# A change to a kernel

A Trainium2 kernel in Tile. Each change is traced through the code before it is run; then its result is given, and at the end why.

## The inputs

From the reference program:

~~~python
D_MODEL = 1024
BATCH = 1
SEQ = 512
DEPTH = 2
CHUNK = 64
EPS = 1e-6
NEG_INF = -1e30
N_BRANCH = 3
BR_WIDTH = 512
SGU_BLOCK = 128
SGU_GROUPS = 8
SGU_GROUP_DIM = BR_WIDTH // SGU_GROUPS
MLA_HEADS = 8
MLA_NOPE = 64
MLA_ROPE = 32
MLA_V = 64
MLA_QK = MLA_NOPE + MLA_ROPE
MLA_Q_RANK = 256
MLA_KV_RANK = 128
ROPE_BASE = 10000.0
Q_BLOCK = 128
CA_HEADS = 8
CA_HEAD_DIM = BR_WIDTH // CA_HEADS
LEFT_CHUNKS = 8
BAND = (LEFT_CHUNKS + 1) * CHUNK
REL_CLIP = 128
IN_WIDTHS = (BR_WIDTH, BR_WIDTH, BR_WIDTH,
             MLA_Q_RANK, MLA_KV_RANK, MLA_ROPE, BR_WIDTH,
             BR_WIDTH, BR_WIDTH, BR_WIDTH, BR_WIDTH,
             N_BRANCH * D_MODEL)
D_IN = sum(IN_WIDTHS)
kernel_name = "hybrid_sgu_mla_chunkattn_streaming"
_drawn_inputs = setup_inputs
def setup_inputs(seed: int = 0) -> dict:
    key = jax.random.key(seed)
    ks = jax.random.split(key, 16)
    f32 = jnp.float32
    L, D = DEPTH, D_MODEL
    nrm = lambda k, shape, s: jax.random.normal(k, shape, f32) * s
    return {
        "x": jax.random.normal(ks[0], (BATCH, SEQ, D), f32),
        "w_in": nrm(ks[1], (L, D, D_IN), D ** -0.5),
        "pre_g": 1.0 + nrm(ks[2], (L, D), 0.1),
        "post_g": 1.0 + nrm(ks[3], (L, D), 0.1),
        "sgu_ln_g": 1.0 + nrm(ks[4], (L, BR_WIDTH), 0.1),
        "sgu_ln_b": nrm(ks[5], (L, BR_WIDTH), 0.02),
        "sgu_w": nrm(ks[6], (L, SGU_GROUPS, SGU_BLOCK, SGU_BLOCK), SGU_BLOCK ** -0.5),
        "sgu_b": 1.0 + nrm(ks[7], (L, SGU_GROUPS, SGU_BLOCK), 0.1),
        "mla_q_norm_g": 1.0 + nrm(ks[8], (L, MLA_Q_RANK), 0.1),
        "mla_kv_norm_g": 1.0 + nrm(ks[9], (L, MLA_KV_RANK), 0.1),
        "mla_w_uq": nrm(ks[10], (L, MLA_Q_RANK, MLA_HEADS * MLA_QK), MLA_Q_RANK ** -0.5),
        "mla_w_ukv": nrm(ks[11], (L, MLA_KV_RANK, MLA_HEADS * (MLA_NOPE + MLA_V)), MLA_KV_RANK ** -0.5),
        "ca_rel_bias": nrm(ks[12], (L, CA_HEADS, 2 * REL_CLIP + 1), 0.5),
        "w_branch": nrm(ks[13], (L, N_BRANCH, BR_WIDTH, D), BR_WIDTH ** -0.5),
        "gate_b": nrm(ks[14], (L, N_BRANCH, D), 0.1),
        "w_out": nrm(ks[15], (L, D, D), D ** -0.5),
    }
def setup_inputs(seed=0):
    import zlib
    import numpy as np
    out = dict(_drawn_inputs(seed))
    spreads = {}
    factors = {'sgu_ln_b': 4.672, 'mla_q_norm_g': 4.733, 'mla_kv_norm_g': 2.946}
    for name, (base, spread) in spreads.items():
        noise = np.random.default_rng([zlib.crc32(name.encode()), seed]).standard_normal(out[name].shape)
        drawn = base * np.exp(spread * noise) if base else spread * noise
        out[name] = __import__('jax').numpy.asarray(drawn.astype(out[name].dtype))
    for name, factor in factors.items():
        out[name] = (out[name] * factor).astype(out[name].dtype)
    return out
~~~

## The kernel

This version passes the check below. Parts that the changes do not touch are left out, as marked.

~~~python
from contextlib import ExitStack
import concourse.bass as bass
import concourse.tile as tile
from concourse import bass_utils, mybir
from concourse.masks import make_identity
from concourse._compat import with_exitstack
F32 = mybir.dt.float32
F32R = mybir.dt.float32r
AF = mybir.ActivationFunctionType
ALU = mybir.AluOpType
AX = mybir.AxisListType
PSUM = bass.MemoryType.PSUM
P = 128
L = 2
D = 1024
S = 512
KT = D // P
TB = S // P
BW = 512
BT = BW // P
H = 8
QK = 96
NOPE = 64
ROPE = 32
HALF = ROPE // 2
# ... lines 26 to 58 stand in the diff
    x1 = dr.tile([S, D], F32, name="x1")
    ZB = 3 * PTS + 2 * P
    g_.memset(PT_h[:, ZB:ZB + P].bitcast(F32), 0.0)
    g_.memset(PT_l[:, ZB:ZB + P].bitcast(F32), 0.0)
    cnt = [0]
    def split_w(src_ap, cols, pool=True):
        raw = wp.tile([P, 1024], F32, name="wraw", tag="wraw", bufs=3)
        nc.sync.dma_start(out=raw[:, :cols], in_=src_ap)
        hi = wp.tile([P, 1024], F32R, name="whi", tag="whi", bufs=4)
        lo = wp.tile([P, 1024], F32R, name="wlo", tag="wlo", bufs=4)
        s_.copy(out=hi[:, :cols], in_=raw[:, :cols])
        e = v_
        if pool:
            cnt[0] += 1
            e = g_ if cnt[0] % 2 == 0 else v_
        e.tensor_tensor(out=lo[:, :cols], in0=raw[:, :cols], in1=f32(hi[:, :cols]), op=ALU.subtract)
        return hi, lo
    def mm3(ps, lh, ll, rh, rl, start, stop):
        t_.matmul(out=ps, lhsT=lh, rhs=rh, start=start, stop=False)
        t_.matmul(out=ps, lhsT=lh, rhs=rl, start=False, stop=False)
        t_.matmul(out=ps, lhsT=ll, rhs=rh, start=False, stop=stop)
    def main():
# ... lines 81 to 129 stand in the diff
        ps = main()
        tbs = slice(tb * P, (tb + 1) * P)
        for j, (hi, lo) in enumerate(pieces):
            for kk in range(2):
                kt = 2 * j + kk
                mm3(ps[:, :n], A_h[:, kt, tbs], A_l[:, kt, tbs],
                    hi[:, kk * n:(kk + 1) * n], lo[:, kk * n:(kk + 1) * n], kt == 0, kt == KT - 1)
        return ps
    def fm_unit(src, done):
        hi, lo = split_w(src, 1024)
        ps = main()
        for kt in range(KT):
            mm3(ps, hi[:, kt * P:(kt + 1) * P], lo[:, kt * P:(kt + 1) * P],
                A_h[:, kt, :], A_l[:, kt, :], kt == 0, kt == KT - 1)
            if kt == KT // 2 - 1:
                yield 2.56
        done(ps)
        yield 2.56
# ... lines 148 to 162 stand in the diff
            ths = []
            def tanh(ps):
                th = tmp_t()
                s_.activation(out=th, in_=ps, func=AF.Tanh, scale=0.5,
                              bias=c["gbh"][:, i * KT + m:i * KT + m + 1])
                ths.append(th)
            yield from fm_unit(wgate[l, i * KT + m], tanh)
            th = ths[0]
            if m % 2 == 0:
                brw = split_w(wbr[l, i, m // 2], 1024)
            pb = main()
            o = (m % 2) * BW
            for kt in range(BT):
                mm3(pb, brw[0][:, o + kt * P:o + (kt + 1) * P], brw[1][:, o + kt * P:o + (kt + 1) * P],
                    ys[kt][0], ys[kt][1], kt == 0, kt == BT - 1)
            if i == 0:
                v_.scalar_tensor_tensor(out=mrg[:, m, :], in0=th, scalar=1.0, in1=pb, op0=ALU.add, op1=ALU.mult)
            else:
                v_.scalar_tensor_tensor(out=th, in0=th, scalar=1.0, in1=pb, op0=ALU.add, op1=ALU.mult)
# ... lines 182 to 190 stand in the diff
        for tb in range(TB):
            ps = tm_unit(pv, BW, tb)
            st = sm.tile([P, 6], F32, name="bst", tag="bst")
            v_.bn_stats(out=st, in_=ps)
            mv = sm.tile([P, 2], F32, name="bmv", tag="bmv")
            v_.bn_aggr(out=mv, in_=st)
            ve = sm.tile([P, 1], F32, name="bve", tag="bve")
            g_.tensor_scalar(out=ve, in0=mv[:, 1:2], scalar1=EPS, scalar2=None, op0=ALU.add)
            r = sm.tile([P, 1], F32, name="br", tag="br")
            g_.tensor_tensor(out=r, in0=ve, in1=mhalf[:, 0:1], op=ALU.pow)
            vn = tmp_t()
# ... lines 202 to 247 stand in the diff
    def ca_qk(l, kind, p, qk):
        hi, lo = qtile("qh"), qtile("ql")
        qk[(kind, p)] = (hi, lo)
        def done(ps):
            if kind == 0:
                s_.activation(out=hi, in_=ps, func=AF.Copy, scale=0.125)
                v_.scalar_tensor_tensor(out=lo, in0=ps, scalar=0.125, in1=f32(hi), op0=ALU.mult, op1=ALU.subtract)
            else:
                split_ps(hi, lo, ps)
# ... lines 257 to 263 stand in the diff
        nn = max(n, 256)
        ps = pss.tile([P, S], F32, name="ps_s", tag="ps_s")
        qs = slice(qb * P, (qb + 1) * P)
        mm3(ps[:, :nn], qh[:, qs], ql[:, qs], kh[:, :nn], kl[:, :nn], True, True)
        return ps, n
    def norm_p(pp, n, se):
        rc = sm.tile([P, 1], F32, name="rc", tag="rc")
        v_.reciprocal(out=rc, in_=se)
        v_.tensor_scalar(out=pp[:, :n], in0=pp[:, :n], scalar1=rc, scalar2=None, op0=ALU.mult)
    def turn_p(pp, qb):
        n = (qb + 1) * P
        pt = tpsum()
        for kb in range(qb + 1):
            t_.transpose(pt[:, kb * P:(kb + 1) * P], pp[:, kb * P:(kb + 1) * P], ident)
        src = pt[:, :n].rearrange("p (k q) -> p k q", k=qb + 1)
        def dst(T):
            b = T[:, qb * P:(qb + 1) * P]
            return bass.AP(b.tensor, b.offset, [list(b.ap[0]), [PTS, qb + 1], [1, P]])
        s_.copy(out=dst(PT_h), in_=src)
        v_.tensor_tensor(out=dst(PT_l), in0=src, in1=f32(dst(PT_h)), op=ALU.subtract)
    def av(h):
        po = pso.tile([P, S], F32, name="po", tag="po")
        for kb in range(TB):
            q0 = min(kb, 2) * P
            n = S - q0
            o = kb * PTS + q0
            lv = vt[:, kb, h * P:(h + 1) * P]
            t_.matmul(out=po[:, q0:], lhsT=lv, rhs=PT_h[:, o:o + n], start=kb == 0, stop=False)
            t_.matmul(out=po[:, q0:], lhsT=lv, rhs=PT_l[:, o:o + n], start=False, stop=kb == TB - 1)
        return po
    def add_halves(po, yo, j):
# ... lines 295 to 302 stand in the diff
        return y
    def split_v(tb, hs, ps_v, nh):
        dv = vt[:, tb, hs * P:(hs + nh) * P].rearrange("p (h s c) -> p h s c", s=2, c=64)
        s_.copy(out=dv[:, :, 0, :], in_=ps_v)
        v_.tensor_tensor(out=dv[:, :, 1, :], in0=ps_v, in1=f32(dv[:, :, 0, :]), op=ALU.subtract)
    def ca_v(l):
        pc = [split_w(wtm[l, 3, j], 1024, False) for j in range(4)]
        for tb in range(TB):
            ps = tm_unit(pc, BW, tb)
# ... lines 312 to 318 stand in the diff
    def ca_p(h, qb, q, k, bias):
        b0 = (h % 2) * 64
        bs = slice(b0, b0 + 64)
        ps, n = scores(q[0][bs], q[1][bs], k[0][bs], k[1][bs], qb)
        pp = p_t(qb)
        mx = sm.tile([P, 1], F32, name="mx", tag="mx")
        v_.tensor_tensor_reduce(out=pp[:, :n], in0=ps[:, :n], in1=bias[:, S - n:S], scale=1.0, scalar=-3e38,
                                op0=ALU.add, op1=ALU.max, accum_out=mx)
        nm = sm.tile([P, 1], F32, name="nm", tag="nm")
        g_.tensor_scalar(out=nm, in0=mx, scalar1=-1.0, scalar2=None, op0=ALU.mult)
        se = sm.tile([P, 1], F32, name="se", tag="se")
        s_.activation(out=pp[:, :n], in_=pp[:, :n], func=AF.Exp, bias=nm, accum_out=se)
        norm_p(pp, n, se)
        return pp
    def mla_p(qb, q, k):
        sc = QK ** -0.5
        ps, n = scores(q[0][0:QK], q[1][0:QK], k[0][0:QK], k[1][0:QK], qb)
        v_.memset(ps[0:64, n - 64:n], NEG)
        nm = sm.tile([P, 1], F32, name="nm", tag="nm")
        v_.tensor_reduce(out=nm, in_=ps[:, :n], axis=AX.X, op=ALU.max, negate=True)
        ns = sm.tile([P, 1], F32, name="mx", tag="mx")
        g_.tensor_scalar(out=ns, in0=nm, scalar1=sc, scalar2=None, op0=ALU.mult)
        pp = p_t(qb)
        se = sm.tile([P, 1], F32, name="se", tag="se")
        s_.activation(out=pp[:, :n], in_=ps[:, :n], func=AF.Exp, bias=ns, scale=sc, accum_out=se)
        norm_p(pp, n, se)
        return pp
    def rope(e, x1_, x2_, cs, sn, view):
        ts = [tmp_t(), tmp_t()]
        tv = [view(ts[i // 2][:, (i % 2) * 256:(i % 2) * 256 + 256]) for i in range(4)]
        e.tensor_tensor(out=tv[0], in0=x1_, in1=cs, op=ALU.mult)
        e.tensor_tensor(out=tv[1], in0=x2_, in1=sn, op=ALU.mult)
        e.tensor_tensor(out=tv[2], in0=x1_, in1=sn, op=ALU.mult)
# ... lines 352 to 358 stand in the diff
        for tb in range(TB):
            ps = tm_unit(pc, 416, tb)
            ss = sm.tile([P, 4], F32, name="ss", tag="ss")
            j = tmp_t()
# ... lines 363 to 370 stand in the diff
            yield 4.2
        rope(g_, krp[:, :, 0:HALF], krp[:, :, HALF:ROPE], cos, sin,
             lambda t: t[:, 0:64].rearrange("p (a b) -> p a b", b=HALF))
    def mla_c(c, st):
        ct = []
        for k in range(3):
# ... lines 377 to 383 stand in the diff
            ct.append(y)
            yield 0.3
        st["ct"] = ct
    def mla_up(l, hh, st):
        ct, krp = st["ct"], st["krp"]
        qh, ql = split_w(wuq[l, hh], 768, False)
        kh, kl = split_w(wukv[l, hh], 512, False)
        st["v", hh] = (kh, kl)
        st["k"] = []
        for tb in range(TB):
            tbs = slice(tb * P, (tb + 1) * P)
            ps = main()
            for kt in range(2):
                mm3(ps[:, 0:384], ct[kt][0][:, tbs], ct[kt][1][:, tbs],
                    qh[:, kt * 384:(kt + 1) * 384], ql[:, kt * 384:(kt + 1) * 384], kt == 0, kt == 1)
# ... lines 399 to 405 stand in the diff
            st["k"].append(kt_)
            yield 1.3
        qv = YT[:, :, 0:384].rearrange("p t (h c) -> p t h c", c=QK)
        sh = [P, TB, 4, HALF]
        rope(v_, qv[:, :, :, NOPE:NOPE + HALF], qv[:, :, :, NOPE + HALF:QK],
             cos.unsqueeze(2).broadcast_to(sh), sin.unsqueeze(2).broadcast_to(sh),
             lambda t: t.rearrange("p (a h b) -> p a h b", h=4, b=HALF))
    def mla_v(l, hh, st):
        ct = st["ct"]
        kh, kl = st["v", hh]
        for tb in range(TB):
            tbs = slice(tb * P, (tb + 1) * P)
            ps = main()
            mm3(ps[:, 0:256], ct[2][0][:, tbs], ct[2][1][:, tbs], kh[:, 256:512], kl[:, 256:512], True, True)
            split_v(tb, hh * 4, ps[:, 0:256].rearrange("p (h c) -> p h c", c=64), 4)
            yield 0.4
    def mla_qk(st, hl, which):
        src = st["k"] if which else [YT[:, tb, :] for tb in range(TB)]
        pt = tpsum()
        for tb in range(TB):
            t_.transpose(pt[0:QK, tb * P:(tb + 1) * P], src[tb][:, hl * QK:(hl + 1) * QK], ident)
        hi, lo = qtile("qh"), qtile("ql")
        split_ps(hi[0:QK], lo[0:QK], pt[0:QK])
        return hi, lo
    def run(gen):
        r = None
        for r in gen:
            pass
# ... lines 434 to 609 stand in the diff
    x = np.asarray(i['x'])
    w = np.asarray(i['w_in'])
    def tm(a, n):
        K = a.shape[1]
        return a.reshape(L, K // 256, 2, P, n).transpose(0, 1, 3, 2, 4).reshape(L, K // 256, P, 2 * n)
    def fm(a):
        K, M = a.shape[1:]
        return a.reshape(L, K // P, P, M // P, P).transpose(0, 3, 2, 1, 4).reshape(L, M // P, P, K)
    r = {'x': x.reshape(S, D)}
    r['wtm'] = np.stack([tm(w[:, :, a:a + 512], 512) for a in (512, 0, 1024, 3488)], 1)
    r['wqd'] = tm(w[:, :, 1536:1952], 416)
    r['wfm'] = fm(np.concatenate([w[:, :, a:a + 512] for a in (2464, 2976, 4000, 1952)], 2))
    r['wgate'] = fm(w[:, :, 4512:])
    uq = np.asarray(i['mla_w_uq'])
    r['wuq'] = np.stack([tm(uq[:, :, h * 384:(h + 1) * 384], 384)[:, 0] for h in range(2)], 1)
    ukv = np.asarray(i['mla_w_ukv'])
    r['wukv'] = ukv.reshape(L, P, 2, 4, 2, 64).transpose(0, 2, 1, 4, 3, 5).reshape(L, 2, P, 512)
    wb = np.asarray(i['w_branch'])
    r['wbr'] = wb.reshape(L, 3, BT, P, 4, 2, P).transpose(0, 1, 4, 3, 5, 2, 6).reshape(L, 3, 4, P, 1024)
    wo = np.asarray(i['w_out'])
# ... lines 630 to 649 stand in the diff
    import concourse.bacc as _bacc
    import concourse.tile as _tile
    from concourse import mybir as _mybir
    from concourse.bass_utils import run_bass_kernel_spmd as _run
    lay = _layout(inputs)
    nc = _bacc.Bacc("TRN2", target_bir_lowering=False, num_devices=1)
    arrays, args = {}, []
    for name in _INS:
        a = _np.ascontiguousarray(lay[name])
        arrays[f"in_{name}_dram"] = a
        args.append(nc.dram_tensor(f"in_{name}_dram", a.shape, _mybir.dt.from_np(a.dtype), kind="ExternalInput").ap())
    for i, (shape, dtype) in enumerate(_OUTS):
        dt = _mybir.dt.from_np(_np.dtype(dtype))
        args.append(nc.dram_tensor(f"out_{i}_dram", shape, dt, kind="ExternalOutput").ap())
# ... lines 664 to 667 left out
~~~

## The check

Each version is built for the chip and then run in the instruction-level simulator with its race detector on. The run must end, and the outputs must be finite and agree with the reference within bounds. A version can fail by a data race, a semaphore race, a deadlock, NaN or inf, wrong values, a read of memory that it has not written, or a refusal by the build. The simulator fills memory that was never written with NaN and refuses most reads of bytes that still belong to an earlier tile. Tile gives a tile its slot at its first write; tiles of one tag take their slots in the order in which the code first writes them, while other ready work may be reordered; a deadlock over slots is found when the kernel is built.

## Change 1, to the kernel above

~~~diff
--- before.py
+++ after.py
@@ -26,33 +26,35 @@
 EPS = 1e-6
 NEG = -1e30
 PTS = 384
+LAG = 3
+RATE = 4.0
 def f32(ap):
     return ap.bitcast(F32)
 @with_exitstack
 def trunk_kernel(ctx, tc, x, wtm, wqd, wuq, wukv, wfm, wgate, wbr, wout,
-                 pre_g, post_g, ln_g, ln_b, sgu_wt, sgu_bt, mla_g, rel, gate_b,
-                 cosd, sind, out):
+                 cols, post_g, ln_g, ln_b, sgu_wt, rel, csnd, out):
     nc = tc.nc
     v_, s_, g_, t_ = nc.vector, nc.scalar, nc.gpsimd, nc.tensor
     cst = ctx.enter_context(tc.tile_pool(name="cst", bufs=1))
     wp = ctx.enter_context(tc.tile_pool(name="wp", bufs=4))
     wk = ctx.enter_context(tc.tile_pool(name="wk", bufs=1))
     sm = ctx.enter_context(tc.tile_pool(name="sm", bufs=4))
-    psm = ctx.enter_context(tc.tile_pool(name="psm", bufs=4, space=PSUM))
+    psm = ctx.enter_context(tc.tile_pool(name="psm", bufs=3, space=PSUM))
     pss = ctx.enter_context(tc.tile_pool(name="pss", bufs=2, space=PSUM))
-    pst = ctx.enter_context(tc.tile_pool(name="pst", bufs=1, space=PSUM))
+    pst = ctx.enter_context(tc.tile_pool(name="pst", bufs=2, space=PSUM))
     pso = ctx.enter_context(tc.tile_pool(name="pso", bufs=1, space=PSUM))
     dr = ctx.enter_context(tc.tile_pool(name="dr", bufs=1, space=bass.MemoryType.DRAM))
     ident = cst.tile([P, P], F32, name="ident")
     make_identity(nc, ident)
     mhalf = cst.tile([P, 4], F32, name="mhalf")
     g_.memset(mhalf, -0.5)
-    cos = cst.tile([P, TB, HALF], F32, name="cos")
-    sin = cst.tile([P, TB, HALF], F32, name="sin")
+    csn = cst.tile([P, 2 * TB, HALF], F32, name="csn")
+    cos, sin = csn[:, 0:TB, :], csn[:, TB:2 * TB, :]
     A_h = cst.tile([P, KT, S], F32R, name="A_h")
     A_l = cst.tile([P, KT, S], F32R, name="A_l")
     mrg = cst.tile([P, KT, S], F32, name="mrg")
     YT = cst.tile([P, TB, BW], F32, name="YT")
+    X = cst.tile([P, 2 * BT, S], F32R, name="X")
     vt = cst.tile([P, TB, 2 * BW], F32R, name="vt")
     PT_h = cst.tile([P, TB * PTS + P], F32R, name="PT_h")
     PT_l = cst.tile([P, TB * PTS + P], F32R, name="PT_l")
@@ -81,49 +83,53 @@
         return psm.tile([P, S], F32, name="pm", tag="pm")
     def tpsum():
         return pst.tile([P, S], F32, name="pt", tag="pt")
-    def rstd_of(ssum, n, k):
+    def rstd_of(ssum, n):
         ms = sm.tile([P, 4], F32, name="ms", tag="ms")
-        g_.tensor_scalar(out=ms[:, :k], in0=ssum, scalar1=1.0 / n, scalar2=EPS, op0=ALU.mult, op1=ALU.add)
+        g_.tensor_scalar(out=ms[:, 0:1], in0=ssum, scalar1=1.0 / n, scalar2=EPS, op0=ALU.mult, op1=ALU.add)
         r = sm.tile([P, 4], F32, name="rs", tag="rs")
-        g_.tensor_tensor(out=r[:, :k], in0=ms[:, :k], in1=mhalf[:, :k], op=ALU.pow)
+        g_.tensor_tensor(out=r[:, 0:1], in0=ms[:, 0:1], in1=mhalf[:, 0:1], op=ALU.pow)
         return r
+    def rstd_rows(ss):
+        ms = sm.tile([P, 4], F32, name="ms", tag="ms")
+        v_.scalar_tensor_tensor(out=ms[:, 0:1], in0=ss[:, 0:1], scalar=EPS, in1=ss[:, 1:2], op0=ALU.add, op1=ALU.add)
+        r = sm.tile([P, 4], F32, name="rs", tag="rs")
+        g_.tensor_tensor(out=r[:, 0:1], in0=ms[:, 0:1], in1=mhalf[:, 0:1], op=ALU.pow)
+        return r
+    def x_rows(tb):
+        return f32(X[:, 2 * tb:2 * tb + 2, :])
     def qtile(nm):
         return wk.tile([P, S], F32R, name=nm, tag="qk", bufs=8)
-    def bias_t():
-        return wk.tile([P, S], F32, name="bias", tag="bias", bufs=2)
-    def kn_t():
-        return wk.tile([P, 4 * QK], F32, name="kn", tag="kn", bufs=4)
+    def bk_t(n):
+        return wk.tile([P, n], F32, name="bk", tag="bk", bufs=4)
     def tmp_t():
-        return wk.tile([P, S], F32, name="tmp", tag="tmp", bufs=3)
+        return wk.tile([P, S], F32, name="tmp", tag="tmp", bufs=4)
     def p_t(qb):
         return wk.tile([P, (qb + 1) * P], F32, name=f"pp{qb}", tag=f"pp{qb}", bufs=1)
-    def norm_x(l, tb, xa, xb, consts):
+    def norm_x(tb, c):
+        xr = x_rows(tb)
         ss = sm.tile([P, 4], F32, name="ss", tag="ss")
         j = tmp_t()
-        s_.activation(out=j, in_=xa, func=AF.Square, accum_out=ss[:, 0:1])
-        s_.activation(out=j, in_=xb, func=AF.Square, accum_out=ss[:, 1:2])
-        sq = sm.tile([P, 4], F32, name="sq", tag="sq")
-        g_.tensor_tensor(out=sq[:, 0:1], in0=ss[:, 0:1], in1=ss[:, 1:2], op=ALU.add)
-        r = rstd_of(sq[:, 0:1], D, 1)
-        for hf, xx in enumerate((xa, xb)):
+        for hf in range(2):
+            s_.activation(out=j, in_=xr[:, hf, :], func=AF.Square, scale=D ** -0.5, accum_out=ss[:, hf:hf + 1])
+        r = rstd_rows(ss)
+        for hf in range(2):
             xs = tmp_t()
-            v_.tensor_scalar(out=xs, in0=xx, scalar1=r[:, 0:1], scalar2=None, op0=ALU.mult)
+            v_.tensor_scalar(out=xs, in0=xr[:, hf, :], scalar1=r[:, 0:1], scalar2=None, op0=ALU.mult)
             pt = tpsum()
             for k in range(4):
                 t_.transpose(pt[:, k * P:(k + 1) * P], xs[:, k * P:(k + 1) * P], ident)
             for k in range(4):
                 d = hf * 4 + k
                 sl = (slice(None), d, slice(tb * P, (tb + 1) * P))
-                pg = consts["pre"][:, d:d + 1]
+                pg = c["pre"][:, d:d + 1]
                 s_.activation(out=A_h[sl], in_=pt[:, k * P:(k + 1) * P], func=AF.Copy, scale=pg)
                 v_.scalar_tensor_tensor(out=A_l[sl], in0=pt[:, k * P:(k + 1) * P], scalar=pg,
                                         in1=f32(A_h[sl]), op0=ALU.mult, op1=ALU.subtract)
     def load_consts(l):
-        c = {}
-        for nm, src, n in (("pre", pre_g, KT), ("gb", gate_b, 3 * KT), ("sb", sgu_bt, H), ("mg", mla_g, 3)):
-            c[nm] = cst.tile([P, n], F32, name=f"c_{nm}_{l}")
-            nc.sync.dma_start(out=c[nm], in_=src[l])
-        c["gbh"] = cst.tile([P, 3 * KT], F32, name=f"c_gbh_{l}")
+        t = cst.tile([P, 4 * KT + H + 3], F32, name=f"col_{l}")
+        nc.sync.dma_start(out=t, in_=cols[l])
+        c = {"pre": t[:, 0:KT], "gb": t[:, KT:4 * KT], "sb": t[:, 4 * KT:4 * KT + H], "mg": t[:, 4 * KT + H:]}
+        c["gbh"] = cst.tile([P, 3 * KT], F32, name=f"gbh_{l}")
         g_.tensor_scalar(out=c["gbh"], in0=c["gb"], scalar1=0.5, scalar2=None, op0=ALU.mult)
         return c
     def tm_unit(pieces, n, tb):
@@ -148,15 +154,17 @@
     def split_ps(hi, lo, ps):
         s_.copy(out=hi, in_=ps)
         v_.tensor_tensor(out=lo, in0=ps, in1=f32(hi), op=ALU.subtract)
-    def silu2(ps):
+    def silu2(ps, long):
         th = tmp_t()
         s_.activation(out=th, in_=ps, func=AF.Tanh, scale=0.5)
-        zs = wk.tile([P, S], F32, name="zs", tag="zs", bufs=2)
+        zs = wk.tile([P, S], F32, name="zs", tag="zs", bufs=2) if long else th
         v_.scalar_tensor_tensor(out=zs, in0=th, scalar=1.0, in1=ps, op0=ALU.add, op1=ALU.mult)
         return zs
-    def y_pair(tag):
-        return (wk.tile([P, S], F32R, name=tag + "h", tag=tag + "h", bufs=4),
-                wk.tile([P, S], F32R, name=tag + "l", tag=tag + "l", bufs=4))
+    def yb_pair():
+        return (wk.tile([P, S], F32R, name="ybh", tag="ybh", bufs=4),
+                wk.tile([P, S], F32R, name="ybl", tag="ybl", bufs=4))
+    def x_pair(k):
+        return X[:, k, :], X[:, BT + k, :]
     def gate_units(l, c, i, ys, last):
         brw = None
         for m in range(KT):
@@ -182,9 +190,9 @@
                 e = v_ if last else g_
                 e.tensor_tensor(out=mrg[:, m, :], in0=mrg[:, m, :], in1=th, op=ALU.add)
             yield 2.56
-    def sgu_v(l, c):
-        lng = bias_t()
-        lnb = bias_t()
+    def sgu_v(l):
+        lng = wk.tile([P, S], F32, name="lng", tag="zs", bufs=2)
+        lnb = wk.tile([P, S], F32, name="lnb", tag="zs", bufs=2)
         nc.sync.dma_start(out=lng, in_=ln_g[l:l + 1, :].broadcast_to([P, BW]))
         nc.sync.dma_start(out=lnb, in_=ln_b[l:l + 1, :].broadcast_to([P, BW]))
         pv = [split_w(wtm[l, 0, j], 1024, False) for j in range(4)]
@@ -202,46 +210,46 @@
             v_.tensor_scalar(out=vn, in0=ps, scalar1=mv[:, 0:1], scalar2=r, op0=ALU.subtract, op1=ALU.mult)
             g_.tensor_tensor(out=vn, in0=vn, in1=lng, op=ALU.mult)
             g_.tensor_tensor(out=vn, in0=vn, in1=lnb, op=ALU.add)
-            s_.copy(out=vt[:, tb, 0:BW], in_=vn)
-            v_.tensor_tensor(out=vt[:, tb, BW:], in0=vn, in1=f32(vt[:, tb, 0:BW]), op=ALU.subtract)
-            yield 5.1
-    def sgu_u(l):
-        pu = [split_w(wtm[l, 1, j], 1024, False) for j in range(4)]
-        for tb in range(TB):
-            ps = tm_unit(pu, BW, tb)
-            s_.copy(out=YT[:, tb, :], in_=ps)
+            hi, lo = x_pair(tb)
+            s_.copy(out=hi, in_=vn)
+            v_.tensor_tensor(out=lo, in0=vn, in1=f32(hi), op=ALU.subtract)
             yield 5.1
     def sgu_mix(l, c):
         raw = wp.tile([P, 1024], F32, name="wraw", tag="wraw", bufs=3)
         nc.sync.dma_start(out=raw, in_=sgu_wt[l])
         g_.affine_select(out=raw.rearrange("p (g t) -> p g t", g=H), in_=raw.rearrange("p (g t) -> p g t", g=H),
                          pattern=[[0, H], [1, P]], compare_op=ALU.is_ge, fill=0.0, base=0, channel_multiplier=-1)
-        wh = wp.tile([P, 1024], F32R, name="whi", tag="whi", bufs=4)
-        wl = wp.tile([P, 1024], F32R, name="wlo", tag="wlo", bufs=4)
+        wh, wl = PT_h[:, 0:1024], PT_l[:, 0:1024]
         s_.copy(out=wh, in_=raw)
         v_.tensor_tensor(out=wl, in0=raw, in1=f32(wh), op=ALU.subtract)
         for g in range(H):
             gs = slice(g * P, (g + 1) * P)
+            cs = slice(g * 64, (g + 1) * 64)
             ps = main()
             po = ps[:, 0:TB * 64].rearrange("p (b c) -> p b c", b=TB)
-            mm3(po, wh[:, gs], wl[:, gs], vt[:, :, g * 64:(g + 1) * 64], vt[:, :, BW + g * 64:BW + (g + 1) * 64],
-                True, True)
-            uu = YT[:, :, g * 64:(g + 1) * 64]
-            v_.scalar_tensor_tensor(out=uu, in0=po, scalar=c["sb"][:, g:g + 1], in1=uu, op0=ALU.add, op1=ALU.mult)
-        yield 2.6
+            mm3(po, wh[:, gs], wl[:, gs], X[:, 0:BT, cs], X[:, BT:2 * BT, cs], True, True)
+            s_.activation(out=mrg[:, 0:TB, cs], in_=po, func=AF.Identity, bias=c["sb"][:, g:g + 1])
+            if g % 4 == 3:
+                yield 1.3
+    def sgu_u(l):
+        pu = [split_w(wtm[l, 1, j], 1024, False) for j in range(4)]
+        for tb in range(TB):
+            ps = tm_unit(pu, BW, tb)
+            v_.tensor_tensor(out=mrg[:, tb, :], in0=ps, in1=mrg[:, tb, :], op=ALU.mult)
+            yield 5.1
     def sgu_z(l):
         pz = [split_w(wtm[l, 2, j], 1024, False) for j in range(4)]
         for tb in range(TB):
             ps = tm_unit(pz, BW, tb)
-            zs = silu2(ps)
-            g_.tensor_tensor(out=YT[:, tb, :], in0=YT[:, tb, :], in1=zs, op=ALU.mult)
+            zs = silu2(ps, False)
+            g_.tensor_tensor(out=mrg[:, tb, :], in0=mrg[:, tb, :], in1=zs, op=ALU.mult)
             yield 5.1
     def sgu_y(ys):
         for k in range(BT):
             pt = tpsum()
             for tb in range(TB):
-                t_.transpose(pt[:, tb * P:(tb + 1) * P], YT[:, tb, k * P:(k + 1) * P], ident)
-            y = y_pair("ya")
+                t_.transpose(pt[:, tb * P:(tb + 1) * P], mrg[:, tb, k * P:(k + 1) * P], ident)
+            y = x_pair(k)
             split_ps(y[0], y[1], pt)
             ys.append(y)
             yield 0.3
@@ -257,7 +265,7 @@
         yield from fm_unit(wfm[l, kind * 4 + p], done)
     def z_unit(l, kind, p, zd):
         def done(ps):
-            zd[p] = silu2(ps)
+            zd[p] = silu2(ps, True)
         yield from fm_unit(wfm[l, kind * 4 + p], done)
     def scores(qh, ql, kh, kl, qb):
         n = (qb + 1) * P
@@ -295,8 +303,7 @@
         tt = tmp_t()
         s_.copy(out=tt[0:64], in_=po[64:128])
         v_.tensor_tensor(out=yo[64 * j:64 * j + 64], in0=po[0:64], in1=tt[0:64], op=ALU.add)
-    def finish_y(yo, zs, tag):
-        y = y_pair(tag)
+    def finish_y(yo, zs, y):
         g_.tensor_tensor(out=yo, in0=yo, in1=zs, op=ALU.mult)
         s_.copy(out=y[0], in_=yo)
         v_.tensor_tensor(out=y[1], in0=yo, in1=f32(y[0]), op=ALU.subtract)
@@ -312,7 +319,7 @@
             split_v(tb, 0, ps.rearrange("p (h c) -> p h c", c=64), H)
             yield 5.1
     def ca_bias(l, h):
-        bias = bias_t()
+        bias = bk_t(S)
         nc.sync.dma_start(out=bias, in_=rel[l, h])
         g_.memset(bias[0:64, S - 64:S], NEG)
         return bias
@@ -352,7 +359,7 @@
         e.tensor_tensor(out=tv[3], in0=x2_, in1=cs, op=ALU.mult)
         e.tensor_tensor(out=x1_, in0=tv[0], in1=tv[1], op=ALU.subtract)
         e.tensor_tensor(out=x2_, in0=tv[2], in1=tv[3], op=ALU.add)
-    def mla_down(l, c, st):
+    def mla_down(l, st):
         pc = [split_w(wqd[l, j], 832, False) for j in range(4)]
         krp = wk.tile([P, TB, ROPE], F32, name="krp", tag="krp")
         st["krp"] = krp
@@ -363,8 +370,8 @@
             s_.activation(out=j[:, 0:256], in_=ps[:, 0:256], func=AF.Square, accum_out=ss[:, 0:1])
             s_.activation(out=j[:, 256:384], in_=ps[:, 256:384], func=AF.Square, accum_out=ss[:, 1:2])
             s_.copy(out=krp[:, tb, :], in_=ps[:, 384:416])
-            rq = rstd_of(ss[:, 0:1], 256, 1)
-            rk = rstd_of(ss[:, 1:2], 128, 1)
+            rq = rstd_of(ss[:, 0:1], 256)
+            rk = rstd_of(ss[:, 1:2], 128)
             v_.tensor_scalar(out=YT[:, tb, 0:256], in0=ps[:, 0:256], scalar1=rq[:, 0:1], scalar2=None, op0=ALU.mult)
             v_.tensor_scalar(out=YT[:, tb, 256:384], in0=ps[:, 256:384], scalar1=rk[:, 0:1], scalar2=None,
                              op0=ALU.mult)
@@ -377,7 +384,7 @@
             pt = tpsum()
             for tb in range(TB):
                 t_.transpose(pt[:, tb * P:(tb + 1) * P], YT[:, tb, k * P:(k + 1) * P], ident)
-            y = y_pair("ya")
+            y = yb_pair()
             mg = c["mg"][:, k:k + 1]
             s_.activation(out=y[0], in_=pt, func=AF.Copy, scale=mg)
             v_.scalar_tensor_tensor(out=y[1], in0=pt, scalar=mg, in1=f32(y[0]), op0=ALU.mult, op1=ALU.subtract)
@@ -399,7 +406,7 @@
             s_.copy(out=YT[:, tb, 0:384], in_=ps[:, 0:384])
             ps = main()
             mm3(ps[:, 0:256], ct[2][0][:, tbs], ct[2][1][:, tbs], kh[:, 0:256], kl[:, 0:256], True, True)
-            kt_ = kn_t()
+            kt_ = bk_t(4 * QK)
             kv = kt_.rearrange("p (h c) -> p h c", c=QK)
             s_.copy(out=kv[:, :, 0:NOPE], in_=ps[:, 0:256].rearrange("p (h c) -> p h c", c=NOPE))
             g_.tensor_copy(out=kv[:, :, NOPE:QK], in_=krp[:, tb:tb + 1, :].broadcast_to([P, 4, ROPE]))
@@ -434,176 +441,147 @@
         return r
     def step(gen):
         return next(gen, None)
-    xs = []
     for tb in range(TB):
-        xa, xb = qtile("xa"), qtile("xb")
-        nc.sync.dma_start(out=f32(xa), in_=x[tb * P:(tb + 1) * P, 0:512])
-        nc.sync.dma_start(out=f32(xb), in_=x[tb * P:(tb + 1) * P, 512:1024])
-        xs.append((f32(xa), f32(xb)))
+        nc.sync.dma_start(out=x_rows(tb), in_=x[tb * P:(tb + 1) * P, :].rearrange("p (a b) -> p a b", a=2))
         if tb == 0:
             cl = [load_consts(0)]
     for tb in range(TB):
-        norm_x(0, tb, *xs[tb], cl[0])
-    nc.sync.dma_start(out=cos, in_=cosd)
-    nc.sync.dma_start(out=sin, in_=sind)
-    cl.append(load_consts(1))
+        norm_x(tb, cl[0])
+    dgen = None
     for l in range(L):
         c = cl[l]
-        if l == 0:
-            vgen = sgu_v(l, c)
-        run(vgen)
         qk, zc, zb, st = {}, {}, {}, {}
         ya, yc, yb = [], [], []
-        run(ca_qk(l, 0, 0, qk))
-        run(ca_qk(l, 1, 0, qk))
-        run(sgu_u(l))
-        run(ca_qk(l, 0, 1, qk))
+        if l == 0:
+            dgen = mla_down(l, st)
+            step(dgen)
+            nc.sync.dma_start(out=csn, in_=csnd)
+            cl.append(load_consts(1))
+        else:
+            st = st1
+        run(dgen)
+        vgen = sgu_v(l)
+        step(vgen)
+        run(mla_c(c, st))
+        run(vgen)
+        run(mla_up(l, 0, st))
+        run(mla_v(l, 0, st))
+        run(z_unit(l, 3, 0, zb))
         run(sgu_mix(l, c))
-        run(ca_qk(l, 1, 1, qk))
-        run(ca_v(l))
+        bq = {(0, w): mla_qk(st, 0, w) for w in range(2)}
         ga = gate_units(l, c, 0, ya, False)
-        gc = gate_units(l, c, 2, yc, False)
-        def part(g, n):
-            for _ in range(3 * n):
-                yield next(g)
-        def fill_c():
+        gb = gate_units(l, c, 1, yb, False)
+        def fill_gen():
+            yield from sgu_u(l)
             yield from sgu_z(l)
-            yield from z_unit(l, 2, 0, zc)
             yield from sgu_y(ya)
-            yield from part(ga, 2)
-            yield from ca_qk(l, 0, 2, qk)
-            yield from ca_qk(l, 1, 2, qk)
-            yield from part(ga, 1)
-            yield from z_unit(l, 2, 1, zc)
-            yield from part(ga, 1)
-            yield from ca_qk(l, 0, 3, qk)
-            yield from ca_qk(l, 1, 3, qk)
-            yield from part(ga, 2)
-            yield from z_unit(l, 2, 2, zc)
-            yield from part(ga, 2)
-            yield from mla_down(l, c, st)
-            yield from z_unit(l, 2, 3, zc)
-            yield from mla_c(c, st)
-            yield from mla_up(l, 0, st)
-        def fill_b():
-            yield from z_unit(l, 3, 0, zb)
-            yield from mla_v(l, 0, st)
-            yield from z_unit(l, 3, 1, zb)
-            yield from part(gc, 3)
-            yield from z_unit(l, 3, 2, zb)
-            yield from part(gc, 1)
-            yield from mla_v(l, 1, st)
-            yield from part(gc, 1)
-            yield from z_unit(l, 3, 3, zb)
-            yield from gc
-        fc, fb = fill_c(), fill_b()
-        credit = [0.0]
-        def fill(g, us):
-            credit[0] += us
-            while credit[0] > 0:
-                t = next(g, None)
+            yield from ga
+            yield from gb
+        fg = fill_gen()
+        ev = [(1, 5, lambda: z_unit(l, 3, 1, zb)),
+              (9, 11, lambda: mla_up(l, 1, st)),
+              (12, 13, lambda: mla_v(l, 1, st)),
+              (14, 17, lambda: z_unit(l, 3, 2, zb)),
+              (22, 25, lambda: z_unit(l, 3, 3, zb)),
+              (28, 29, lambda: ca_qk(l, 0, 0, qk)),
+              (29, 30, lambda: ca_qk(l, 1, 0, qk)),
+              (32, 33, lambda: ca_qk(l, 0, 1, qk)),
+              (33, 34, lambda: ca_qk(l, 1, 1, qk)),
+              (35, 38, lambda: ca_v(l)),
+              (39, 40, lambda: z_unit(l, 2, 0, zc)),
+              (41, 42, lambda: ca_qk(l, 0, 2, qk)),
+              (42, 43, lambda: ca_qk(l, 1, 2, qk)),
+              (45, 46, lambda: z_unit(l, 2, 1, zc)),
+              (49, 50, lambda: ca_qk(l, 0, 3, qk)),
+              (50, 51, lambda: ca_qk(l, 1, 3, qk)),
+              (53, 54, lambda: z_unit(l, 2, 2, zc)),
+              (60, 61, lambda: z_unit(l, 2, 3, zc))]
+        live = []
+        credit = 0.0
+        pps, bias, yo = {}, {}, None
+        NS = 16 * TB
+        for i in range(NS + LAG + 1):
+            h, qb = divmod(i, TB)
+            if h < H:
+                pps[i] = mla_p(qb, bq[h, 0], bq[h, 1])
+            elif h < 2 * H:
+                p = (h - H) // 2
+                pps[i] = ca_p(h - H, qb, qk[(0, p)], qk[(1, p)], bias[h - H])
+            if H <= h + 1 < 2 * H and qb == 1:
+                bias[h + 1 - H] = ca_bias(l, h + 1 - H)
+            if h + 1 < H:
+                o = 2 if h + 1 == 4 else 0
+                if o <= qb < o + 2:
+                    bq[h + 1, qb - o] = mla_qk(st, (h + 1) % 4, qb - o)
+            ha, qa = divmod(i - LAG - 1, TB)
+            if i > LAG and qa == TB - 1:
+                p = (ha % H) // 2
+                if ha % 2 == 0:
+                    yo = wk.tile([P, S], F32, name="yo", tag="yo", bufs=1)
+                add_halves(av(ha % H), yo, ha % 2)
+                if ha % 2 == 1:
+                    if ha < H:
+                        yb.append(finish_y(yo, zb[p], yb_pair()))
+                    else:
+                        yc.append(finish_y(yo, zc[p], x_pair(p)))
+            if LAG <= i < NS + LAG:
+                turn_p(pps.pop(i - LAG), (i - LAG) % TB)
+            credit += RATE
+            live += [[b, g()] for a, b, g in ev if a == i]
+            for e in list(live):
+                while i == e[0] or credit > 0:
+                    t = next(e[1], None)
+                    if t is None:
+                        live.remove(e)
+                        break
+                    credit -= t
+            while credit > 0:
+                t = next(fg, None)
                 if t is None:
                     break
-                credit[0] -= t
-        pps, bias, bq, yos = {}, {0: ca_bias(l, 0)}, {}, {}
-        up1 = None
-        for i in range(16 * TB + 3):
-            h, qb = divmod(i, TB)
-            if h < 2 * H:
-                if h < H:
-                    p = h // 2
-                    pps[i] = ca_p(h, qb, qk[(0, p)], qk[(1, p)], bias[h])
-                    if qb == 1 and h < H - 1:
-                        bias[h + 1] = ca_bias(l, h + 1)
-                else:
-                    pps[i] = mla_p(qb, bq[h - H, 0], bq[h - H, 1])
-            nb = h + 1 - H
-            if 0 <= nb < H:
-                if nb == 0:
-                    if qb == 2:
-                        run(fc)
-                    if qb == 3:
-                        bq[0, 0] = mla_qk(st, 0, 0)
-                        bq[0, 1] = mla_qk(st, 0, 1)
-                else:
-                    o = 2 if nb == 4 else 0
-                    if nb == 4 and qb == 0:
-                        up1 = mla_up(l, 1, st)
-                        step(up1)
-                        step(up1)
-                    if nb == 4 and qb == 1:
-                        run(up1)
-                    if qb == o:
-                        bq[nb, 0] = mla_qk(st, nb % 4, 0)
-                    if qb == o + 1:
-                        bq[nb, 1] = mla_qk(st, nb % 4, 1)
-            ha, qa = divmod(i - 3, TB)
-            if i >= 3 and qa == TB - 1:
-                p = (ha % H) // 2
-                if ha % 2 == 0:
-                    yos[0] = wk.tile([P, S], F32, name="yo", tag="yo", bufs=1)
-                add_halves(av(ha % H), yos[0], ha % 2)
-                if ha % 2 == 1:
-                    if ha < H:
-                        yc.append(finish_y(yos[0], zc[p], "yc"))
-                    else:
-                        yb.append(finish_y(yos[0], zb[p], "ya"))
-            if 2 <= i < 16 * TB + 2:
-                turn_p(pps.pop(i - 2), (i - 2) % TB)
-            fill(fc if h < H else fb, 4.6 if h < H else 2.7)
-        run(fb)
-        run(gate_units(l, c, 1, yb, True))
+                credit -= t
+        run(fg)
+        run(gate_units(l, c, 2, yc, True))
         for m in range(KT):
             s_.activation(out=A_h[:, m, :], in_=mrg[:, m, :], func=AF.Copy, scale=0.25)
             v_.scalar_tensor_tensor(out=A_l[:, m, :], in0=mrg[:, m, :], scalar=0.25, in1=f32(A_h[:, m, :]),
                                     op0=ALU.mult, op1=ALU.subtract)
         pg = []
         for hf in range(2):
-            t = bias_t()
+            t = bk_t(S)
             nc.sync.dma_start(out=t, in_=post_g[l:l + 1, hf * 512:(hf + 1) * 512].broadcast_to([P, 512]))
             pg.append(t)
-        xsrc = x if l == 0 else x1
-        o0 = []
+        xsrc, xdst = (x, x1) if l == 0 else (x1, out)
         sss = []
-        po = [split_w(wout[l, 0, j], 1024, False) for j in range(4)]
-        for tb in range(TB):
-            ps = tm_unit(po, BW, tb)
-            ss = sm.tile([P, 4], F32, name="ss", tag="ss")
-            j = tmp_t()
-            s_.activation(out=j, in_=ps, func=AF.Square, accum_out=ss[:, 0:1])
-            o = YT[:, tb, :]
-            s_.copy(out=o, in_=ps)
-            o0.append(o)
-            sss.append(ss)
-        po = [split_w(wout[l, 1, j], 1024, False) for j in range(4)]
-        for tb in range(TB):
-            rows = slice(tb * P, (tb + 1) * P)
-            ps = tm_unit(po, BW, tb)
-            ss = sss[tb]
-            j = tmp_t()
-            s_.activation(out=j, in_=ps, func=AF.Square, accum_out=ss[:, 1:2])
-            sq = sm.tile([P, 4], F32, name="sq", tag="sq")
-            g_.tensor_tensor(out=sq[:, 0:1], in0=ss[:, 0:1], in1=ss[:, 1:2], op=ALU.add)
-            r = rstd_of(sq[:, 0:1], D, 1)
-            xn = []
-            if l < L - 1 and tb > 0:
-                norm_x(l + 1, tb - 1, *xns, cl[l + 1])
-            for hf, src in enumerate((o0[tb], ps)):
-                xt = f32(qtile("xt"))
-                nc.sync.dma_start(out=xt, in_=xsrc[rows, hf * 512:(hf + 1) * 512])
-                t = tmp_t()
-                v_.scalar_tensor_tensor(out=t, in0=src, scalar=r[:, 0:1], in1=pg[hf], op0=ALU.mult, op1=ALU.mult)
-                v_.tensor_tensor(out=xt, in0=xt, in1=t, op=ALU.add)
-                dst = x1 if l < L - 1 else out
-                nc.sync.dma_start(out=dst[rows, hf * 512:(hf + 1) * 512], in_=xt)
-                xn.append(xt)
-            xns = xn
+        for tb in range(TB):
+            nc.sync.dma_start(out=x_rows(tb), in_=xsrc[tb * P:(tb + 1) * P, :].rearrange("p (a b) -> p a b", a=2))
+        for hf in range(2):
+            po = [split_w(wout[l, hf, j], 1024, False) for j in range(4)]
+            for tb in range(TB):
+                ps = tm_unit(po, BW, tb)
+                if hf == 1 and l < L - 1 and tb > 0:
+                    norm_x(tb - 1, cl[l + 1])
+                if hf == 0:
+                    sss.append(sm.tile([P, 4], F32, name="sso", tag="sso"))
+                ss = sss[tb]
+                s_.activation(out=tmp_t(), in_=ps, func=AF.Square, scale=D ** -0.5, accum_out=ss[:, hf:hf + 1])
+                o = YT[:, tb, :] if hf == 0 else tmp_t()
+                v_.tensor_tensor(out=o, in0=ps, in1=pg[hf], op=ALU.mult)
+                if hf == 0:
+                    continue
+                r = rstd_rows(ss)
+                xr = x_rows(tb)
+                for k, src in enumerate((YT[:, tb, :], o)):
+                    v_.scalar_tensor_tensor(out=xr[:, k, :], in0=src, scalar=r[:, 0:1], in1=xr[:, k, :],
+                                            op0=ALU.mult, op1=ALU.add)
+                nc.sync.dma_start(out=xdst[tb * P:(tb + 1) * P, :].rearrange("p (a b) -> p a b", a=2), in_=xr)
         if l < L - 1:
-            vgen = sgu_v(l + 1, cl[l + 1])
-            step(vgen)
-            norm_x(l + 1, TB - 1, *xns, cl[l + 1])
-_INS = ['x', 'wtm', 'wqd', 'wuq', 'wukv', 'wfm', 'wgate', 'wbr', 'wout', 'pre_g', 'post_g', 'ln_g', 'ln_b',
-        'sgu_wt', 'sgu_bt', 'mla_g', 'rel', 'gate_b', 'cosd', 'sind']
+            st1 = {}
+            dgen = mla_down(l + 1, st1)
+            step(dgen)
+            norm_x(TB - 1, cl[l + 1])
+_INS = ['x', 'wtm', 'wqd', 'wuq', 'wukv', 'wfm', 'wgate', 'wbr', 'wout', 'cols', 'post_g', 'ln_g', 'ln_b',
+        'sgu_wt', 'rel', 'csnd']
 _OUTS = [((512, 1024), 'float32')]
 def _layout(i):
     import numpy as np
@@ -630,20 +608,19 @@
     r['wout'] = np.stack([tm(wo[:, :, h * 512:(h + 1) * 512], 512) for h in range(2)], 1)
     def col(a):
         return a.reshape(L, -1, P).transpose(0, 2, 1)
-    r['pre_g'] = col(np.asarray(i['pre_g']))
+    r['cols'] = np.concatenate([col(np.asarray(i['pre_g'])), col(np.asarray(i['gate_b']).reshape(L, 3 * D)),
+                                np.asarray(i['sgu_b']).transpose(0, 2, 1), col(np.asarray(i['mla_q_norm_g'])),
+                                col(np.asarray(i['mla_kv_norm_g']))], 2)
     r['post_g'] = np.asarray(i['post_g'])
     r['ln_g'] = np.asarray(i['sgu_ln_g'])
     r['ln_b'] = np.asarray(i['sgu_ln_b'])
     r['sgu_wt'] = np.asarray(i['sgu_w']).transpose(0, 3, 1, 2).reshape(L, P, H * P)
-    r['sgu_bt'] = np.asarray(i['sgu_b']).transpose(0, 2, 1)
-    r['mla_g'] = col(np.concatenate([np.asarray(i['mla_q_norm_g']), np.asarray(i['mla_kv_norm_g'])], 1))
     d = 384 + np.arange(P)[:, None] - np.arange(S)[None, :]
     r['rel'] = np.asarray(i['ca_rel_bias'])[:, :, np.clip(d, -128, 128) + 128]
-    r['gate_b'] = col(np.asarray(i['gate_b']).reshape(L, 3 * D))
     inv = (np.float32(10000.0) ** (-np.arange(HALF, dtype=np.float32) / np.float32(HALF))).astype(np.float32)
     ang = np.arange(S, dtype=np.float32)[:, None] * inv[None, :]
-    for nm, f in (('cosd', np.cos), ('sind', np.sin)):
-        r[nm] = f(ang).astype(np.float32).reshape(TB, P, HALF).transpose(1, 0, 2)
+    r['csnd'] = np.concatenate([f(ang).astype(np.float32).reshape(TB, P, HALF).transpose(1, 0, 2)
+                                for f in (np.cos, np.sin)], 1)
     return r
 def kernel(**inputs):
     import numpy as _np
~~~

### Trace

1. The hunks in diff order:
   - Pools: `psm` 4 to 3, `pst` 1 to 2. `csn` replaces `cos`/`sin`; new `X` is [P, 8, 512] F32R.
   - `rstd_of`, `rstd_rows`, `norm_x` and `load_consts` change. Tag `bk` replaces `bias`/`kn`, and `tmp` goes to 4.
   - `silu2`, `yb_pair` and `x_pair`: pairs a and c now live in `X`; only b keeps a tag.
   - SGU: v goes to `X`, mixing weights to `PT_h`/`PT_l` [0:1024], u/z work to `mrg[:, 0:4]`.
   - Driver: MLA first, then chunk attention. `fill_gen` and an `ev` list share `credit`, RATE 4.0, LAG 3.
   - Output: residual in `X`, tag `sso`, `mla_down` of the next layer started early.
   - Host: `cols`, `csnd`.

2. PSUM and SBUF room. Banks are 3+2+2+1 = 8, exactly the eight per partition that the Trainium skill's PSUM page gives. SBUF changes per partition: `X` +16384, two y tags of 4×2048 gone −16384, `tmp` +2048, `bias`+`kn` 4096+6144 replaced by `bk` 8192, so −2048. The net is 0, and the merged constants do not grow. Space is not at issue.

3. Do the mixing weights in `PT_h[:, 0:1024]` destroy the zero block? `ZB` = 3*384+256 = 1408, so it occupies 1408..1535 and is untouched. `av` reads 0..511, 512..895, 1024..1279 and 1408..1663; everything below 1024 that it reads is rewritten by `turn_p` for qb 0..3. This closes.

4. Norm arithmetic: Square with `scale=D ** -0.5` sums to sum(x²)/1024; `rstd_rows` adds both halves and EPS, then raises to −0.5. The post norm computes ps*pg, then *r + x, the old product. `sso` needs four live tiles and has four. `csn` is written by DMA before the `rope` at the end of `mla_down`. Column ranges of `cols` are 8, 24, 8, 3, matching `4 * KT + H + 3` = 43. These hold.

5. Credit by hand. i=0: credit 4.0, no event, `fg` is called. `sgu_u` runs `pu = [split_w(wtm[l, 1, j], 1024, False) for j in range(4)]` and the tb=0 unit, yielding 5.1; credit −1.1. The list `pu` stays in use for tb=1, 2, 3.
   i=1: credit 2.9, event `(1, 5, z_unit(l, 3, 1, zb))` goes live and is called twice (0.34, then −2.22). i=2: 1.78, the event ends and `fg` emits tb=1. i=3 emits tb=2, i=4 has −0.42 and emits nothing, i=5 emits tb=3.

6. Which slots does that interleaving need? `hi` is tag `whi`, bufs=4, and `lo` is `wlo`, bufs=4. After i=0 all four of each hold `pu[0..3]`, since every later `tm_unit(pu, BW, tb)` reads all four. At i=1 `fm_unit` calls `split_w(src, 1024)`, a fifth `whi` tile. Its first write waits for a `pu` release, which needs the tb=3 matmuls, emitted at i=5.

7. Could the scheduler move tb=1..3 ahead of the z unit? Their matmuls are otherwise ready, so the escape must be tested on PSUM. Both units take `main()`, tag `pm`. The code first writes the z unit's `pm` at i=1 and tb=1's `pm` at i=2. Tiles of one tag are first written in code order, so tb=1's `pm` cannot be written before the z unit's. The z unit's first write is `mm3(ps, hi[...], ...)`, which needs the fifth `whi` tile. The cycle is: fifth `whi` → release of `pu` → tb=3 matmul → `pm` order → z unit matmul → fifth `whi`. The third `pm` buffer gives no way round it, because order and not room blocks.

8. Does the same shape recur? `sgu_z` takes four `pz` at i=6 and emits tb=0, 1, 2 at i=6, 7, 8, leaving credit −4.82. i=9 gives −0.82. At i=10 credit 3.18 starts `mla_up(l, 1, st)`, which needs two more `whi` tiles while tb=3 of `sgu_z` comes only at i=11. That is the same cycle. The old `fill_c` was one sequential generator, so its four-piece units finished before the next `split_w`.

9. Preamble: `step(dgen)` holds four pieces, but only `norm_x` or constant loads come between, then `run(dgen)`. `step(vgen)` is followed by `mla_c`, which uses `tpsum()` and no `split_w`. No extra weight tile is taken there.

10. Is `X` still in use by `ya` when `yc` is written? Continuing the credit, after i=34 `ga` has had 22 of its 24 calls. `ca_v` and later events take i=35..43. At i=43, `divmod(39, 4)` = (9, 3), so `finish_y(yo, zc[p], x_pair(p))` with p=0 overwrites `X[:, 0]` and `X[:, 4]`. The 24th `ga` call, which multiplies by `ys[0]` for m=7, is emitted at i=44. It would read the c branch's pair, giving finite wrong values. Dependency tracking follows code order and cannot mend this.

11. Other lifetimes. `yb` is complete at i=35, and `gb` starts after `ga` ends at i=44, so it finds four entries. `zs` holds at most two: zb[0] is consumed at i=11, before zb[2] at i=14. `qk` holds eight at i=30: four for MLA head 7 and four for the first CA pair, within eight. `vt`: `av(7)` is emitted at i=35 before `ca_v` begins, and `ca_v` ends by i=38, before `av(8)` at i=39. These close.

12. Weighing. Two faults follow: the slot cycle on `whi`/`wlo` against `pm` order at i=0..5, and the overwritten `X` pair at i=43. The first is fixed by code order and tile counts, independent of timing, and would be found when the kernel is built, before any value exists. The forecast is a deadlock over slots; wrong values would follow only if the build got through.

Verdict before the run: it deadlocks (chance of passing: 4 in 100).

### Result

The version deadlocked.

~~~text
DeadlockException: Deadlock detected!
Tile wraw_1209 (needed by I-1210, InstDMACopy from kernel.py::68) is waiting for a slot of tag 'wraw' (without tag= or offset=, a tile's tag is its name) of pool 'wp' (bufs=3); all of that tag's slots are held by wraw_1197, wraw_1203, wraw_969.
Tile whi_971 (needed by I-973, InstTensorCopy from kernel.py::71) is waiting for a slot of tag 'whi' (without tag= or offset=, a tile's tag is its name) of pool 'wp' (bufs=4); all of that tag's slots are held by whi_897, whi_903, whi_909, whi_915.
Tile po_1493 (needed by I-1494, InstMatmult from kernel.py::299) is waiting for a slot of tag 'po' (without tag= or offset=, a tile's tag is its name) of pool 'pso' (bufs=1); all of that tag's slots are held by po_1266.
Tile pt_1619 (needed by I-1620, InstMatmult from kernel.py::285) is waiting for a slot of tag 'pt' (without tag= or offset=, a tile's tag is its name) of pool 'pst' (bufs=2); all of that tag's slots are held by pt_1510, pt_1581.
Tile pp2_1687 (needed by I-1689, InstActivation from kernel.py::350) is waiting for a slot of tag 'pp2' (without tag= or offset=, a tile's tag is its name) of pool 'wk' (bufs=1); all of that tag's slots are held by pp2_1408.
If the tiles on a line above must be live at the same time, raise bufs= for their tag or give some of them another tag.
  line 641, in kernel: with _tile.TileContext(nc) as tc:
~~~

## Trying a fix

Steps 5 to 8 found this: `whi_897` to `whi_915` are `pu`, `whi_971` with `wraw_969` is the z unit's. Until `sgu_u` has emitted its last unit, and again while `sgu_z` has units left to emit, no other unit that calls `split_w` may interrupt the fill. The same slip: `ca_v` at i=35 meets two weights held by `ga`; ending `ga` first also cures step 10.

~~~diff
--- before.py
+++ after.py
@@ -479,5 +479,5 @@
             yield from gb
         fg = fill_gen()
-        ev = [(1, 5, lambda: z_unit(l, 3, 1, zb)),
+        ev = [(9, 10, lambda: z_unit(l, 3, 1, zb)),
               (9, 11, lambda: mla_up(l, 1, st)),
               (12, 13, lambda: mla_v(l, 1, st)),
@@ -488,4 +488,5 @@
               (32, 33, lambda: ca_qk(l, 0, 1, qk)),
               (33, 34, lambda: ca_qk(l, 1, 1, qk)),
+              (34, 34, lambda: ga),
               (35, 38, lambda: ca_v(l)),
               (39, 40, lambda: z_unit(l, 2, 0, zc)),
~~~

The eight SGU calls now end at i=8, before the z unit at i=10 and `mla_up` at i=11; `mla_v` ends at i=13 before `ga` starts. `ga` ends at i=34, so `ca_v` finds four free weight slots at i=36 and `X` is free at i=43. `fg` then passes the exhausted `ga` and starts `gb` at i=46. Every deadline still precedes its consumer. An unseen fault in the many other hunks is the remaining risk. Chance of passing: 85 in 100.

The patched version was refused by the build.

~~~text
DOES NOT COMPILE: [INTERNAL_ERROR] [NCC_INLA001] Unhandled exception with message: === BIR verification failed ===
Reason: Instruction output is consumed by FP32r matmult I-814 but is not rounded to FP32r
Instruction: I-100
Opcode: DMACopy
Instruction Source: (DMACopy: I-100)Source Kernel "kernel:"File "kernel.py",line 445
Output index: 0
Argument AP:
Access Pattern: [[4096,128],[1,1024]]
Offset: 0
Memory Location: {X_93}@SB<0,74912>(128x16384)#Internal DebugInfo: <X_93||[128, 8, 512]>
[cut]
~~~

### A second try, on top of the first

The run shows that the first fault is gone: no slot is reported, and the build now refuses something which the deadlock hid. The message, cut after its trace, names DMACopy I-100, 1024 elements per partition at offset 0 of `X_93` ([128, 8, 512]): the first `x_rows(0)` load. FP32r matmult I-814 consumes those bytes, likely in `sgu_mix` through `X[:, 0:BT, cs]`. The change shares `X` between raw residual rows and matmul operands; `f32(X[...])` lets unrounded data in, and the check does not accept the later rounding as cover. The residual add through `xr` is the same slip. Rows need FP32 storage that no FP32r matmul reads. A second 16384-byte tile costs space; `mrg` has the same shape and is free whenever rows live.

~~~diff
--- before.py
+++ after.py
@@ -97,5 +97,5 @@
         return r
     def x_rows(tb):
-        return f32(X[:, 2 * tb:2 * tb + 2, :])
+        return mrg[:, 2 * tb:2 * tb + 2, :]
     def qtile(nm):
         return wk.tile([P, S], F32R, name=nm, tag="qk", bufs=8)
~~~

Every remaining writer of `X` writes it as F32R, and `mrg` feeds F32 transposes and elementwise work, and no FP32r matmul. The first rows are read by `norm_x` before `sgu_mix` writes `mrg`; later rows load after the copies into `A_h` and `A_l`, and their last reads precede the next layer's `sgu_mix`. No tile is added. The zero `memset` of `PT_h` passed before. The remaining risk is a value fault or race that no run has yet reached. Chance of passing: 86 in 100.

The patched version passed the check.

The patched version passes, so the check sees no slot cycle, unrounded operand or wrong value; it was not run on a chip. It cures both faults. It gives up the z unit inside `sgu_u`, `mla_up` inside `sgu_z`, `ga` running past `ca_v`, and residual rows in `X`. The entry `(34, 34, lambda: ga)` was not tested alone. The spacing rests on `RATE` and the event indices, since the loop holds no guard.

## Why change 1 failed

The rule that decides the deadlock is the check's own: tiles of one tag are first written in code order. That `pm` order closes the loop is likely, since no `pm` line is printed; the remaining lines of the message are probably knock-on waits. Before the change, `yield from` in the single `fill_c` ran each four-piece unit to its end before the next unit started, and only `ga` was paused there, between its `m` steps.

The second fault follows another rule, which the build's message gives: an output that an FP32r matmul consumes must be rounded to FP32r. Giving a tile the F32R type does not round what a DMA writes through an F32 view. The kernel before the change also loaded rows through `f32(xa)`, but into tiles of their own, and the printed code feeds those to no FP32r matmul. The change put rows and operands into one tile, where the build judged them together. In the printed order `sgu_v` overwrites all of `X` with rounded values before `sgu_mix` reads it, so no matmul multiplies raw rows; the last patch separates the storage to meet the build's rule and does not change the values. With rows in `mrg`, the printed writers of `X` all write it as F32R.

On a chip. The build stops while the instructions are being ordered, so no program exists and nothing reaches a chip.

The trace in hindsight. The forecast of the first result was right. Steps 5 to 7 decided it, and the slots that the message names fit them.

No run settles step 8 (`mla_up` at i=10) or step 10 (`X` overwritten at i=43) by itself. Recounting gives 22 `ga` calls after i=34, so step 10 stands as a reading of the code. In the patched version `ga` ends at i=34, before the first c pair is written.

Two doors were missed. At i=35 `ga` is inside m=7 holding `brw` and its gate weights, while `ca_v` takes four `whi` tiles. Step 12 also counts two faults, but `X` held unrounded rows as well as matmul operands, which the build refused once the deadlock was gone. Step 1 lists the residual in `X`; asking who writes each F32R tile, and through which view, would have shown it.

To carry over. When a change lets generators that share weight and PSUM tags interleave at their yields, count the tiles each holds across a yield, and check whether another unit's first write in the shared PSUM tag falls before the trip that frees them. When it also merges storage, check that no DMA or compute output lands unrounded in an FP32r matmul's operand tile, even if a later write covers it; the zero `memset` of `PT_h` through an F32 view is accepted.
